# A change to a kernel

A Trainium2 kernel in raw Bass. Each change is traced through the code before it is run; then its result is given, and at the end why.

## The inputs

From the reference program:

~~~python
D_MODEL = 1024
BATCH = 1
SEQ = 256
DEPTH = 1
GRID_W = 64
CTX_LEN = 256
N_HEADS = 8
HEAD_DIM = 128
D_GDN = N_HEADS * HEAD_DIM
CONV_K = 5
GDN_CHUNK = 64
SGU_GROUPS = 8
SGU_GROUP_DIM = 128
D_SGU = SGU_GROUPS * SGU_GROUP_DIM
SGU_CHUNK = 128
ROWS_PER_CHUNK = SGU_CHUNK // GRID_W
N_EXPERT_GROUPS = 4
EXPERTS_PER_GROUP = 8
N_EXPERTS = N_EXPERT_GROUPS * EXPERTS_PER_GROUP
TOP_K = 2
D_EXPERT = 256
N_MOD = 6
EPS = 1e-6
COL_BETA = 3 * D_GDN
COL_A = COL_BETA + 2 * N_HEADS
COL_Z = COL_A + 2 * N_HEADS
COL_U = COL_Z + D_GDN
COL_V = COL_U + D_SGU
COL_GATE = COL_V + D_SGU
D_IN = COL_GATE + 2 * D_MODEL
DEPTH_2 = 2
N_AB = (DEPTH_2 + 1) // 2
N_C = DEPTH_2 // 2
A_HEADS = 8
A_KV_HEADS = 2
A_HEAD_DIM = 64
A_WIDTH = A_HEADS * A_HEAD_DIM
A_KV_WIDTH = A_KV_HEADS * A_HEAD_DIM
WINDOW = 128
Q_BLOCK = WINDOW
ROPE_BASE = 10000.0
B_WIDTH = D_MODEL // 2
CONV_W = 3
AB_IN_WIDTH = 2 * A_WIDTH + 2 * A_KV_WIDTH + 4 * B_WIDTH
AB_OUT_WIDTH = A_WIDTH + B_WIDTH
C_HEADS = 8
def setup_inputs(seed=0):
    out = dict(first_inputs(seed))
    for name, value in second_inputs(seed + 1).items():
        if name != "x":
            out[name + "_2"] = value
    return out
def setup_inputs(seed=0):
    import zlib
    import numpy as np
    out = dict(_drawn_inputs(seed))
    spreads = {}
    factors = {'ctx': 3.47,
     'c_ctx': 4.837,
     'gdn_norm_g': 3.363,
     'sgu_ln_g': 3.5,
     'sgu_ln_b': 8.0,
     'sgu_b': 3.494,
     'router_group_b': 45.946,
     'router_expert_b': 16.329,
     'ctx_2': 6.731,
     'b_ada_2': 3.404,
     'sink_ab_2': 64.0,
     'gnorm_c_2': 142.631}
    for name, (base, spread) in spreads.items():
        noise = np.random.default_rng([zlib.crc32(name.encode()), seed]).standard_normal(out[name].shape)
        drawn = base * np.exp(spread * noise) if base else spread * noise
        out[name] = __import__('jax').numpy.asarray(drawn.astype(out[name].dtype))
    for name, factor in factors.items():
        out[name] = (out[name] * factor).astype(out[name].dtype)
    return out
~~~

## The kernel

This version passes the check below. Parts that the changes do not touch are left out, as marked.

~~~python
import math
from contextlib import ExitStack
import numpy as np
import concourse.bass as bass
import concourse.mybir as mybir
F32 = mybir.dt.float32
I32 = mybir.dt.int32
ALU = mybir.AluOpType
ACT = mybir.ActivationFunctionType
AX = mybir.AxisListType
P = 128
D = 1024
KT = D // P
L = 256
TT = L // P
# ... lines 16 to 26 left out
GROUPS = 4
PER_GROUP = 8
N_EXPERTS = GROUPS * PER_GROUP
# ... lines 30 to 36 left out
ROUTER = GROUPS + N_EXPERTS
# ... lines 38 to 70 left out
    half = A_DIM // 4
# ... lines 72 to 101 left out
        self.ring, self.loaded, self.used = ring, loaded, used
# ... lines 103 to 122 left out
def build(nc, w, out, const_dram):
    _, parts, (small, ffn_end) = shape_constants()
    with ExitStack() as whole:
        def sem(name):
            return whole.enter_context(nc.semaphore(name))
# ... lines 128 to 139 left out
        ps = whole.enter_context(nc.psum_tensor("ps", [P, 8, 512], F32))
# ... lines 141 to 148 left out
        xs = sb(whole, "xs", [P, TT, D])
        high = whole.enter_context(ExitStack())
        stat = sb(whole, "stat", [P, 16])
        stream = Stream(ring, [sem(f"panel_loaded{i}") for i in range(RING)], [sem(f"panel_used{i}") for i in range(RING)])
        add = stream.panels.append
        def add_cols(src, cols, width=PANEL):
            add(lambda slot: [(src[:, :, cols:cols + width], slot[:, :, 0:width])])
        ktp = lambda a: a.rearrange("(kt p) n -> p kt n", p=P)
        pkt = lambda a: a.rearrange("(p kt) n -> p kt n", kt=KT)
        w_in, ada = ktp(w["w_in"][0]), pkt(w["ada_w"][0])
# ... lines 159 to 172 left out
        for i in range(6):
            merge.append(len(stream.panels))
            add_cols(ktp(w[("w_branch_a", "w_branch_b", "w_out")[i // 2]][0]), i % 2 * PANEL)
            ada2[0].append(len(stream.panels))
            add_cols(pkt(w["w_ada_2"][0]), i * PANEL)
# ... lines 178 to 181 left out
        for i in range(7):
            ab_in.append(len(stream.panels))
            add_cols(ktp(w["w_in_ab_2"][0]), i * PANEL, PANEL if i < 6 else HALF)
            if i < 6:
                ada2[1].append(len(stream.panels))
                add_cols(pkt(w["w_ada_2"][1]), i * PANEL)
        AB_OUT = len(stream.panels)
        for i in range(2):
            add_cols(ktp(w["w_out_ab_2"][0]), i * PANEL)
        C_IN = len(stream.panels)
        for i in (2, 3, 4, 5, 0, 1, 6, 7, 8, 9):
            add_cols(ktp(w["w_in_c_2"][0]), i * PANEL)
        C_OUT = len(stream.panels)
        for i in range(2):
            add_cols(ktp(w["w_out_c_2"][0]), i * PANEL)
# ... lines 197 to 216 left out
            sem = stage_sems(scope, prefix + "_")
# ... lines 218 to 250 left out
            sem = stage_sems(scope, name + "_")
            dot_x, mod_done, summed = sem("dot_x"), sem("mod_done"), sem("summed")
            loaded, c_loaded, c_ready = sem("loaded"), sem("c_loaded"), sem("c_ready")
# ... lines 254 to 299 left out
        def transpose_in(pe, bank, src, n, name=None):
# ... lines 301 to 303 left out
        def norm_modulate(eng, done, base, x, rstd, gm, shift, tmp, out_t):
            eng.scalar_tensor_tensor(out=tmp, in0=x, scalar=rstd, in1=gm, op0=ALU.mult, op1=ALU.mult).then_inc(done, 1)
            eng.wait_ge(done, base + 1)
            return eng.tensor_tensor(out_t, tmp, shift, ALU.add)
        eps = sb(whole, "eps", [P, 2])
        cact = sb(whole, "cact", [P, 4, KT])
        with ExitStack() as first:
# ... lines 311 to 321 left out
            with ExitStack() as scope:
# ... lines 323 to 331 left out
                def loads(sp, loaded):
# ... lines 333 to 335 left out
                    sp.dma_start(xs[:, :, :], w["x"][0].rearrange("(t p) d -> p t d", p=P)).then_inc(loaded, 16)
# ... lines 337 to 344 left out
                gm = sb(scope, "gm", [P, 2, D])
                tmp = sb(scope, "tmp", [P, 2, D])
                ssem = stage_sems(scope, "norm_")
                squares, std, rstd_done = ssem("squares"), ssem("std"), ssem("rstd")
                gm_done, x_steps, c_steps = ssem("gm"), ssem("x_steps"), ssem("c_steps")
                turned, moved_a, moved_v = ssem("turned"), ssem("moved_a"), ssem("moved_v")
                seqs = (xs, cs)
                with nc.Block() as block:
                    @block.scalar
                    def _(act):
                        for j in range(2):
                            for t in range(TT):
                                act.activation(hTx[:, 4 * (t % 2):4 * (t % 2) + 4].rearrange("p a b -> p (a b)"), seqs[j][:, t],
                                               ACT.Square, accum_out=stat[:, 2 * j + t:2 * j + t + 1]).then_inc(squares, 1)
                                act.wait_ge(squares, 2 * j + t + 1)
                        act.wait_ge(rstd_done, 1)
                        act.activation(stat[:, 4:8], stat[:, 4:8], ACT.Sqrt).then_inc(std, 1)
# ... lines 362 to 366 left out
                    def _(dve):
                        dve.wait_ge(squares, 4)
                        dve.tensor_scalar(stat[:, 4:8], stat[:, 0:4], 1.0 / D, EPS, ALU.mult, ALU.add).then_inc(rstd_done, 1)
                        for j in range(2):
                            dve.scalar_tensor_tensor(out=gm[:, j], in0=mix[:, j, 1], scalar=1.0, in1=gmix[:, :],
                                                     op0=ALU.add, op1=ALU.mult).then_inc(gm_done, 1)
                        dve.wait_ge(std, 1)
                        dve.reciprocal(stat[:, 8:12], stat[:, 4:8]).then_inc(rstd_done, 1)
                        dve.wait_ge(rstd_done, 2)
                        dve.wait_ge(gm_done, 2)
                        for t in range(TT):
                            norm_modulate(dve, x_steps, 2 * t, xs[:, t], stat[:, 8 + t:9 + t], gm[:, 0], mix[:, 0, 0],
                                          tmp[:, t], tmp[:, t]).then_inc(x_steps, 1)
                        norm_modulate(dve, x_steps, 2 * TT, cs[:, 1], stat[:, 11:12], gm[:, 1], mix[:, 1, 0], cs[:, 1], cs[:, 1]).then_inc(x_steps, 1)
# ... lines 381 to 385 left out
                    def _(pool):
# ... lines 387 to 391 left out
                        link(pool.tensor_scalar(cs[:, 0], cs[:, 0], stat[:, 10:11], None, ALU.mult))
                        link(pool.tensor_tensor(cs[:, 0], cs[:, 0], gm[:, 1], ALU.mult))
                        link(pool.tensor_tensor(cs[:, 0], cs[:, 0], mix[:, 1, 0], ALU.add))
                    @block.tensor
                    def _(pe):
                        pe.wait_ge(x_steps, 2 * TT + 2)
                        pe.wait_ge(c_steps, 3)
                        for kt in range(KT):
                            cols = slice(kt * P, kt * P + P)
                            transpose_in(pe, kt, lambda i: (cs, tmp)[i // TT][:, i % TT, cols], 2 * TT).then_inc(turned, 1)
# ... lines 402 to 414 left out
                loaded, proj, padded, conved, silued = ssem("loaded"), ssem("proj"), ssem("padded"), ssem("conved"), ssem("silued")
# ... lines 416 to 605 left out
            with ExitStack() as scope:
# ... lines 607 to 630 left out
                lows = [otok[:, 0], xs[:, 0]]
                sols = [otok[:, 1], xs[:, 1]]
                blocks = lambda a: a.rearrange("p (i j) -> p i j", j=BLK)
                low_dram = nc.dram_tensor("gdn_low", (2, NB, 2 * UNITS, BLK, BLK), F32, kind="Internal").ap()
                t_dram = nc.dram_tensor("gdn_t", (2, NB, 2 * UNITS, BLK, BLK), F32, kind="Internal").ap()
                tt_dram = nc.dram_tensor("gdn_tt", (2, NB, 2 * UNITS, BLK, BLK), F32, kind="Internal").ap()
# ... lines 637 to 1065 left out
            mods = sb(first, "mods", [P, 4, D])
# ... lines 1067 to 1070 left out
            with ExitStack() as scope:
# ... lines 1072 to 1085 left out
                loaded, turned, turned_copied, proj, moved = (ssem(n) for n in ("loaded", "turned", "turned_copied", "proj", "moved"))
                o_step, o_std, v_step, v_std, v_out = (ssem(n) for n in ("o_step", "o_std", "v_step", "v_std", "v_out"))
                bias_loaded = ssem("bias_loaded")
                dot, total, put = ada_side(scope, "rest", [(rest[k], [(cact[:, 0], mods[:, k // 2, k % 2 * PANEL:(k % 2 + 1) * PANEL])])
# ... lines 1090 to 1095 left out
                with nc.Block() as block:
                    @block.sync
                    def _(sp):
# ... lines 1099 to 1104 left out
                        for r in range(4):
                            sp.dma_start(mods[:, r], row_bcast(w["ada_b"][0, (2 + r) * D:(3 + r) * D])).then_inc(bias_loaded, 16)
# ... lines 1107 to 1235 left out
            with ExitStack() as scope:
# ... lines 1237 to 1246 left out
                with nc.Block() as block:
                    @block.sync
                    def _(sp):
                        sp.dma_start(xs[:, :, :], w["x"][0].rearrange("(t p) d -> p t d", p=P)).then_inc(x_loaded, 16)
# ... lines 1251 to 1284 left out
                    def _(dve):
# ... lines 1286 to 1302 left out
                        for i in range(2 * TT):
                            t, cols = i % TT, slice(i // TT * PANEL, i // TT * PANEL + PANEL)
                            dve.wait_ge(outed, i + 1)
                            dve.tensor_tensor(part_b[:, t, cols], ps[:, (4 + i) % BANKS], mods[:, 0, cols], ALU.mult).then_inc(scaled, 1)
                            dve.wait_ge(scaled, i + 1)
                            dve.wait_ge(x_loaded, 16)
                            dve.tensor_tensor(xs[:, t, cols], xs[:, t, cols], part_b[:, t, cols], ALU.add).then_inc(added, 1)
# ... lines 1310 to 1316 left out
            with ExitStack() as ffn:
# ... lines 1318 to 1324 left out
                h2 = otok
# ... lines 1326 to 1334 left out
                rounds = [("m", 0), ("m", 1), ("x", 0), ("m", 2), ("x", 1), ("m", 3), ("x", 2), ("m", 4), ("x", 3), ("m", 5), ("m", 6), ("m", 7)]
                assert sorted(rounds) == [("m", i) for i in range(N_EXPERTS // ROUND)] + [("x", i) for i in range(EXTRA // ROUND)]
                first_slot = lambda q: P * rounds[q][1] + (MAIN if rounds[q][0] == "x" else 0)
                n_loads = {"m": (2, 2, 2), "x": (2 * ROUND, 2 * ROUND, ROUND)}
                landed = lambda q, k: 16 * sum(n_loads[kind][k] for kind, _ in rounds[:q + 1])
                def load_up(sp, q, half, ids):
                    kind, i = rounds[q]
# ... lines 1342 to 1344 left out
                    if kind == "m":
                        for j, src in enumerate((w1, w3)):
                            sp.dma_start(dst[:, :, j], src[:, i * ROUND:(i + 1) * ROUND, rows]).then_inc(done, 16)
                    else:
                        for g in range(ROUND):
                            e, needed = ids[g]
                            for j, src in enumerate((w1, w3)):
                                sp.dma_start(dst[:, g, j], src[:, e, rows], cond=needed).then_inc(done, 16)
                def load_down(sp, q, ids):
                    kind, i = rounds[q]
                    if kind == "m":
                        for j, dst in enumerate((near[:, 0:SET // 2], far[:, SET:])):
                            e = i * ROUND + 2 * j
                            sp.dma_start(dst.rearrange("p (g n) -> p g n", g=2), w2[:, e:e + 2]).then_inc(c_in, 16)
                    else:
                        for g in range(ROUND):
                            e, needed = ids[g]
                            sp.dma_start(set_c(g), w2[:, e], cond=needed).then_inc(c_in, 16)
                with ExitStack() as scope:
                    grow = sb(scope, "grow", [P, D])
                    gm = sb(scope, "gm2", [P, D])
                    h2T = sb(scope, "h2T", [P, KT, L])
                    wide32 = lambda n: sb(scope, n, [P, TT, GROUPS, PER_GROUP])
                    full1, full2, either, rank, late = (wide32(n) for n in ("full1", "full2", "either", "rank", "late"))
                    row32 = lambda n: sb(scope, n, [P, N_EXPERTS])
                    count, windows, off, alt = (row32(n) for n in ("count", "windows", "off", "alt"))
                    more = sb(scope, "more", [P, N_EXPERTS, PER_GROUP - 1])
                    owner = sb(scope, "owner", [P, EXTRA, N_EXPERTS])
                    extra_f = sb(scope, "extra_f", [P, EXTRA + 1])
                    sqr = sb(scope, "sqr", [P, D])
                    wr = sb(scope, "wr", [P, KT, ROUTER])
                    br = sb(scope, "br", [P, ROUTER])
                    logits = sb(scope, "logits", [P, TT, ROUTER])
                    order = sb(scope, "order", [P, PER_GROUP])
                    one = lambda n, k: sb(scope, n, [P, TT, k])
                    gtop, gdiff, gexp, ghot, gprob = one("gtop", 1), one("gdiff", GROUPS), one("gexp", GROUPS), one("ghot", GROUPS), one("gprob", 1)
                    chosen = sb(scope, "chosen", [P, TT, GROUPS, PER_GROUP])
                    lin, top, hot1, hot2, tie = (one("lin", PER_GROUP), one("top", 1), one("hot1", PER_GROUP), one("hot2", PER_GROUP),
                                                 one("tie", PER_GROUP))
                    e2, w_1, w_2 = one("e2", 1), one("w_1", 1), one("w_2", 1)
                    ssem = stage_sems(scope, "route_")
                    loaded, squares, steps, std, turned, moved, routed, ge_done, e2_done, chain, ordered, chosen_done, ranked, gated, slotted, rowed = (
                        ssem(n) for n in ("loaded", "squares", "steps", "std", "turned", "moved", "routed", "ge_done", "e2_done", "chain", "ordered", "chosen_done",
                                          "ranked", "gated", "slotted", "rowed"))
                    with nc.Block() as block:
# ... lines 1390 to 1397 stand in the diff
                            sp.dma_start(slots[:, :], const_dram[:, at:at + n]).then_inc(loaded, 16)
                            at, n = parts["slot_col"]
                            sp.dma_start(slot_col[:, :], const_dram[:, at:at + n]).then_inc(loaded, 16)
                            load_up(sp, 0, 0, None)
                            load_up(sp, 0, 1, None)
                            load_down(sp, 0, None)
                        @block.gpsimd
                        def _(pool):
                            for i in range(PER_GROUP):
                                ins = pool.memset(order[:, i:i + 1], float(PER_GROUP - i))
                            ins.then_inc(ordered, 1)
                        @block.scalar
                        def _(act):
                            for t in range(TT):
                                if t:
                                    act.wait_ge(squares, t)
                                act.activation(sqr[:, :], xs[:, t], ACT.Square, accum_out=stat[:, t:t + 1]).then_inc(squares, 1)
                            act.wait_ge(steps, 1)
                            act.activation(stat[:, 2:4], stat[:, 2:4], ACT.Sqrt).then_inc(std, 1)
                            for i in range(4):
                                act.wait_ge(turned, i + 1)
                                act.copy(h2T[:, 2 * i:2 * i + 2], ps[:, i].rearrange("p (k t) -> p k t", k=2)).then_inc(moved, 1)
                            act.wait_ge(chain, 3)
                            act.activation(gexp[:, :, :], gdiff[:, :, :], ACT.Exp).then_inc(ge_done, 1)
                            act.wait_ge(chain, 17)
                            act.activation(e2[:, :, :], top[:, :, :], ACT.Exp).then_inc(e2_done, 1)
                            act.wait_ge(rowed, 1)
                            act.copy(gate_rows[:, :, :], ps[:, 6].rearrange("p (j t) -> p j t", j=TOP_K))
                            act.wait_ge(rowed, 2)
                            act.copy(slot_rows[:, :, :], ps[:, 7].rearrange("p (j t) -> p j t", j=TOP_K))
                        @block.tensor
                        def _(pe):
                            def rows_of(bank, columns):
                                for j, column in enumerate(columns):
                                    for t in range(TT):
                                        ins = pe.matmul(ps[:, bank, (TT * j + t) * P:(TT * j + t + 1) * P], column[:, t].to_broadcast([P, P]), ident,
                                                        start=True, stop=True)
                                ins.then_inc(rowed, 1)
                            pe.wait_ge(steps, 3 + 2 * TT)
                            for i in range(4):
                                transpose_in(pe, i, lambda m: h2[:, m % TT, (2 * i + m // TT) * P:(2 * i + m // TT + 1) * P], 4).then_inc(turned, 1)
                            pe.wait_ge(moved, 4)
                            pe.wait_ge(loaded, 112)
                            for t in range(TT):
                                for kt in range(KT):
                                    ins = pe.matmul(ps[:, 4, ROUTER * t:ROUTER * (t + 1)], h2T[:, kt, t * P:(t + 1) * P], wr[:, kt],
                                                    start=(kt == 0), stop=(kt == KT - 1))
                            ins.then_inc(routed, 1)
                            pe.wait_ge(chosen_done, 1)
                            flat = either[:, :, :, :].rearrange("p t g e -> p t (g e)")
                            pe.matmul(ps[:, 5, 0:N_EXPERTS], tri[:, 0], flat[:, 0], start=True, stop=True)
                            pe.matmul(ps[:, 5, N_EXPERTS:2 * N_EXPERTS], tri[:, 0], flat[:, 1], start=True, stop=False)
                            pe.matmul(ps[:, 5, N_EXPERTS:2 * N_EXPERTS], ones, flat[:, 0], start=False, stop=True)
                            pe.matmul(ps[:, 5, 2 * N_EXPERTS:3 * N_EXPERTS], ones, flat[:, 0], start=True, stop=False)
                            pe.matmul(ps[:, 5, 2 * N_EXPERTS:3 * N_EXPERTS], ones, flat[:, 1], start=False, stop=True).then_inc(ranked, 1)
                            pe.wait_ge(gated, 1)
                            rows_of(6, (w_1, w_2))
                            pe.wait_ge(slotted, TOP_K)
                            rows_of(7, slot_of)
                        @block.vector
                        def _(dve):
                            dve.wait_ge(squares, TT)
                            dve.tensor_scalar(stat[:, 2:4], stat[:, 0:2], 1.0 / D, EPS, ALU.mult, ALU.add).then_inc(steps, 1)
                            dve.wait_ge(loaded, 112)
                            dve.scalar_tensor_tensor(out=gm[:, :], in0=mods[:, 2], scalar=1.0, in1=grow[:, :], op0=ALU.add, op1=ALU.mult).then_inc(steps, 1)
                            dve.wait_ge(std, 1)
# ... lines 1464 to 1471 stand in the diff
                            dve.wait_ge(ordered, 1)
                            link(dve.tensor_tensor(logits[:, :, :], ps[:, 4, 0:TT * ROUTER].rearrange("p (t r) -> p t r", t=TT),
                                                   br[:, :].unsqueeze(1).to_broadcast([P, TT, ROUTER]), ALU.add))
                            group, expert = logits[:, :, 0:GROUPS], logits[:, :, GROUPS:].rearrange("p t (g e) -> p t g e", g=GROUPS)
                            link(dve.tensor_reduce(gtop[:, :, :], group, AX.X, ALU.max))
                            link(dve.tensor_tensor(gdiff[:, :, :], group, wide(gtop, GROUPS), ALU.subtract))
                            def first_top(hot, diff, n):
                                weights = order[:, PER_GROUP - n:].unsqueeze(1).to_broadcast([P, TT, n])
                                link(dve.tensor_scalar(hot, diff, 0.0, None, ALU.is_ge))
                                link(dve.tensor_tensor(hot, hot, weights, ALU.mult))
                                link(dve.tensor_reduce(gtop[:, :, :], hot, AX.X, ALU.max))
                                link(dve.tensor_tensor(hot, hot, wide(gtop, n), ALU.is_equal))
                            first_top(ghot[:, :, :], gdiff[:, :, :], GROUPS)
                            link(dve.tensor_tensor(chosen[:, :, :, :], expert, ghot[:, :, :].unsqueeze(3).to_broadcast([P, TT, GROUPS, PER_GROUP]),
                                                   ALU.mult))
                            link(dve.tensor_reduce(lin[:, :, :], chosen[:, :, :, :].rearrange("p t g e -> p t e g"), AX.X, ALU.add))
                            link(dve.tensor_reduce(top[:, :, :], lin[:, :, :], AX.X, ALU.max))
                            link(dve.tensor_tensor(lin[:, :, :], lin[:, :, :], wide(top, PER_GROUP), ALU.subtract))
                            first_top(hot1[:, :, :], lin[:, :, :], PER_GROUP)
                            link(dve.scalar_tensor_tensor(out=lin[:, :, :], in0=hot1[:, :, :], scalar=MASKED, in1=lin[:, :, :],
                                                          op0=ALU.mult, op1=ALU.add))
                            link(dve.tensor_reduce(top[:, :, :], lin[:, :, :], AX.X, ALU.max))
                            link(dve.tensor_tensor(tie[:, :, :], lin[:, :, :], wide(top, PER_GROUP), ALU.subtract))
                            first_top(hot2[:, :, :], tie[:, :, :], PER_GROUP)
                            over_groups = lambda a: a.unsqueeze(2).to_broadcast([P, TT, GROUPS, PER_GROUP])
                            group_hot = ghot[:, :, :].unsqueeze(3).to_broadcast([P, TT, GROUPS, PER_GROUP])
                            link(dve.tensor_tensor(full1[:, :, :, :], group_hot, over_groups(hot1[:, :, :]), ALU.mult))
                            link(dve.tensor_tensor(full2[:, :, :, :], group_hot, over_groups(hot2[:, :, :]), ALU.mult))
                            dve.tensor_tensor(either[:, :, :, :], full1[:, :, :, :], full2[:, :, :, :], ALU.add).then_inc(chosen_done, 1)
                            dve.wait_ge(ge_done, 1)
                            link(dve.tensor_reduce(gprob[:, :, :], gexp[:, :, :], AX.X, ALU.add))
                            link(dve.reciprocal(gprob[:, :, :], gprob[:, :, :]))
                            dve.wait_ge(e2_done, 1)
                            link(dve.tensor_scalar(w_1[:, :, :], e2[:, :, :], 1.0, None, ALU.add))
                            link(dve.reciprocal(w_1[:, :, :], w_1[:, :, :]))
                            link(dve.tensor_tensor(w_1[:, :, :], w_1[:, :, :], gprob[:, :, :], ALU.mult))
                            dve.tensor_tensor(w_2[:, :, :], w_1[:, :, :], e2[:, :, :], ALU.mult).then_inc(gated, 1)
                            dve.wait_ge(ranked, 1)
                            flat = lambda a: a[:, :, :, :].rearrange("p t g e -> p t (g e)")
                            link(dve.tensor_copy(flat(rank), ps[:, 5, 0:TT * N_EXPERTS].rearrange("p (t e) -> p t e", t=TT)))
                            link(dve.tensor_copy(count[:, :], ps[:, 5, TT * N_EXPERTS:(TT + 1) * N_EXPERTS]))
                            link(dve.tensor_tensor(more[:, :, :], count[:, :].unsqueeze(2).to_broadcast([P, N_EXPERTS, PER_GROUP - 1]),
                                                   slots[:, WIN:L:WIN].unsqueeze(1).to_broadcast([P, N_EXPERTS, PER_GROUP - 1]), ALU.is_gt))
                            link(dve.tensor_reduce(windows[:, :], more[:, :, :], AX.X, ALU.add))
                            link(dve.tensor_tensor_scan(off[:, :], ones[:, 0:N_EXPERTS], windows[:, :], 0.0, ALU.mult, ALU.add))
# ... lines 1517 to 1530 left out
                                                   slots[:, 0:EXTRA].unsqueeze(2).to_broadcast([P, EXTRA, N_EXPERTS]), ALU.is_le))
                            link(dve.tensor_reduce(extra_f[:, 0:EXTRA], owner[:, :, :], AX.X, ALU.add))
                            link(dve.tensor_scalar(extra_f[:, 0:EXTRA], extra_f[:, 0:EXTRA], float(N_EXPERTS - 1), None, ALU.min))
                            link(dve.tensor_copy(extra_f[:, EXTRA:], off[:, N_EXPERTS - 1:]))
                            link(dve.tensor_copy(extra_ids[:, :], extra_f[:, :]))
                with ExitStack() as scope:
                    pick = sb(scope, "pick", [P, 2, TT, P])
                    back = sb(scope, "back", [P, 2, L])
                    twice = sb(scope, "twice", [P, TOP_K, L])
                    silu1 = sb(scope, "silu1", [P, D_EXPERT])
                    hid = sb(scope, "hid", [P, D_EXPERT])
                    hidT = sb(scope, "hidT", [P, 2, P])
                    y = sb(scope, "y", [P, 2, D])
                    xg = hTx[:, :, :].rearrange("p k t -> p (k t)").rearrange("p (b k s) -> p b k s", b=2, k=KT)
                    ssem = stage_sems(scope, "moe_")
                    g_done, g_moved_a, g_moved_v, half_up, up_done, silu_done, hid_done, t_done, t_moved = (
                        ssem(n) for n in ("g_done", "g_moved_a", "g_moved_v", "half_up", "up_done", "silu_done", "hid_done", "t_done", "t_moved"))
                    d_done, y_moved_a, y_moved_v, c_done, hit, picked, doubled, backed = (
                        ssem(n) for n in ("d_done", "y_moved_a", "y_moved_v", "c_done", "hit", "picked", "doubled", "backed"))
                    N = len(rounds)
                    U_BANK, G_BANK, T_BANK, D_BANK = 4, 5, 7, 5
                    window = lambda g: slice(g * WIN, (g + 1) * WIN)
                    with nc.Block() as block:
                        @block.sync
                        def _(sp):
                            total = sp.value_load(extra_ids[0:1, EXTRA:], min_val=0, max_val=EXTRA)
                            for q in range(1, N):
                                kind, i = rounds[q]
                                ids = None
                                if kind == "x":
                                    ids = [(sp.value_load(extra_ids[0:1, x:x + 1], min_val=0, max_val=N_EXPERTS - 1), total > x)
                                           for x in range(i * ROUND, (i + 1) * ROUND)]
                                sp.wait_ge(half_up, q)
                                load_up(sp, q, 0, ids)
                                sp.wait_ge(up_done, q)
                                load_up(sp, q, 1, ids)
                                sp.wait_ge(d_done, 2 * q)
                                load_down(sp, q, ids)
                            sp.wait_ge(half_up, N)
                            assert ab_in[0] % RING == 1
                            stream.issue(sp, ab_in[0] + 2)
                            sp.wait_ge(d_done, 2 * N)
                            stream.issue(sp, ab_in[0] + 3)
                        @block.tensor
                        def _(pe):
# ... lines 1576 to 1586 stand in the diff
                                pe.wait_ge((a_in, b_in)[half], landed(q, half))
                                if half == 0:
                                    if q:
                                        pe.wait_ge(hid_done, q)
                                    pe.wait_ge(g_moved_a, q + 1)
                                else:
                                    pe.wait_ge(g_moved_v, q + 1)
                                weights = by_window((set_a, set_b)[half])
                                for k in range(KT // 2):
                                    for g in range(ROUND):
                                        ins = pe.matmul(ps[window(g), U_BANK].rearrange("p (w f) -> p w f", w=2), xg[:, q % 2, half * KT // 2 + k, window(g)], weights[:, g, :, k],
                                                        start=(half == 0 and k == 0), stop=(half == 1 and k == KT // 2 - 1))
                                ins.then_inc((half_up, up_done)[half], 1)
                            def turn(q):
                                pe.wait_ge(hid_done, q + 1)
                                if q:
                                    pe.wait_ge(t_moved, q)
                                for f in range(2):
                                    ins = pe.transpose(ps[:, T_BANK, f * P:(f + 1) * P], hid[:, f:D_EXPERT:2], ident)
                                ins.then_inc(t_done, 1)
                            def combine(q):
                                pe.wait_ge(backed, q + 1)
                                for t in range(TT):
                                    for half in range(2):
                                        pe.wait_ge((y_moved_a, y_moved_v)[half], q + 1)
                                        ins = pe.matmul(ps[:, 2 * t + half], back[:, q % 2, t * P:(t + 1) * P], y[:, q % 2, half * PANEL:(half + 1) * PANEL],
                                                        start=(q == 0), stop=(q == N - 1))
                                ins.then_inc(c_done, 1)
                            def down(q):
                                pe.wait_ge(c_in, landed(q, 2))
                                pe.wait_ge(t_moved, q + 1)
                                for half in range(2):
                                    if q + 1 < N:
                                        pe.wait_ge((g_moved_a, g_moved_v)[half], q + 2)
                                    else:
                                        pe.wait_ge((y_moved_a, y_moved_v)[half], q)
                                    for f in range(2):
                                        for g in range(ROUND):
                                            rows = set_c(g).rearrange("p (f n) -> p f n", f=2)
# ... lines 1626 to 1638 stand in the diff
                            combine(N - 1)
                        @block.scalar
                        def _(act):
                            def move_gathered(q):
                                act.wait_ge(g_done, 2 * q + 1)
                                if q >= 2:
                                    act.wait_ge(up_done, q - 1)
                                act.copy(xg[:, q % 2, 0:KT // 2], ps[:, G_BANK].rearrange("p (k s) -> p k s", k=KT // 2)).then_inc(g_moved_a, 1)
                            move_gathered(0)
                            for q in range(N):
                                act.wait_ge(up_done, q + 1)
                                if q:
                                    act.wait_ge(hid_done, q)
                                act.activation(silu1[:, :], ps[:, U_BANK, 0:D_EXPERT], ACT.Silu).then_inc(silu_done, 1)
                                if q + 1 < N:
                                    move_gathered(q + 1)
                                act.wait_ge(t_done, q + 1)
                                if q:
                                    act.wait_ge(d_done, 2 * q)
                                act.copy(hidT[:, :, :], ps[:, T_BANK, 0:2 * P].rearrange("p (f s) -> p f s", f=2)).then_inc(t_moved, 1)
                                act.wait_ge(d_done, 2 * q + 1)
                                if q >= 2:
                                    act.wait_ge(c_done, q - 1)
                                act.copy(y[:, q % 2, 0:PANEL], ps[:, D_BANK]).then_inc(y_moved_a, 1)
                        @block.vector
                        def _(dve):
                            def choose(q):
                                iota = slots[:, first_slot(q):first_slot(q) + P]
                                if q >= 2:
                                    dve.wait_ge(g_done, 2 * q - 2)
                                for t in range(TT):
                                    dve.tensor_scalar(pick[:, q % 2, t], iota, slot_of[1][:, t], None, ALU.is_equal).then_inc(hit, 1)
                                    dve.wait_ge(hit, TT * q + t + 1)
                                    dve.scalar_tensor_tensor(out=pick[:, q % 2, t], in0=iota, scalar=slot_of[0][:, t], in1=pick[:, q % 2, t],
                                                             op0=ALU.is_equal, op1=ALU.add).then_inc(picked, 1)
                            def give_back(q):
                                mine = slot_col[:, first_slot(q) // P:first_slot(q) // P + 1]
                                if q:
                                    dve.wait_ge(backed, q)
                                dve.scalar_tensor_tensor(out=twice[:, :, :], in0=slot_rows[:, :, :], scalar=mine, in1=gate_rows[:, :, :],
                                                         op0=ALU.is_equal, op1=ALU.mult).then_inc(doubled, 1)
                                dve.wait_ge(doubled, q + 1)
                                if q >= 2:
                                    dve.wait_ge(c_done, q - 1)
                                dve.tensor_tensor(back[:, q % 2], twice[:, 0], twice[:, 1], ALU.add).then_inc(backed, 1)
                            def move_gathered(q):
# ... lines 1685 to 1687 left out
                                dve.tensor_copy(xg[:, q % 2, KT // 2:], ps[:, G_BANK + 1].rearrange("p (k s) -> p k s", k=KT // 2)).then_inc(g_moved_v, 1)
# ... lines 1689 to 1705 left out
                with ExitStack() as scope:
# ... lines 1707 to 1710 left out
                    loaded, steps, squares, std = (ssem(n) for n in ("loaded", "steps", "squares", "std"))
                    with nc.Block() as block:
# ... lines 1713 to 1719 left out
                        def _(dve):
                            for t in range(TT):
                                dve.tensor_tensor(acc[:, t].rearrange("p (c n) -> p c n", c=2), ps[:, 2 * t:2 * t + 2],
                                                  mods[:, 3].rearrange("p (c n) -> p c n", c=2), ALU.mult).then_inc(steps, 1)
                                dve.wait_ge(steps, 2 * t + 1)
                                dve.tensor_tensor(xs[:, t], xs[:, t], acc[:, t], ALU.add).then_inc(steps, 1)
                            dve.wait_ge(squares, TT)
                            dve.tensor_scalar(stat[:, 2:4], stat[:, 0:2], 1.0 / D, EPS, ALU.mult, ALU.add).then_inc(steps, 1)
                            dve.wait_ge(std, 1)
                            dve.reciprocal(stat[:, 4:6], stat[:, 2:4]).then_inc(steps, 1)
                            dve.wait_ge(steps, 2 * TT + 2)
                            dve.wait_ge(loaded, 16)
                            for t in range(TT):
                                dve.scalar_tensor_tensor(out=xs[:, t], in0=xs[:, t], scalar=stat[:, 4 + t:5 + t], in1=grow[:, :],
                                                         op0=ALU.mult, op1=ALU.mult)
                        @block.scalar
                        def _(act):
                            for t in range(TT):
                                act.wait_ge(steps, 2 * t + 2)
                                if t:
                                    act.wait_ge(squares, t)
                                act.activation(sqr[:, :], xs[:, t], ACT.Square, accum_out=stat[:, t:t + 1]).then_inc(squares, 1)
                            act.wait_ge(steps, 2 * TT + 1)
                            act.activation(stat[:, 2:4], stat[:, 2:4], ACT.Sqrt).then_inc(std, 1)
        with ExitStack() as second:
# ... lines 1745 to 1750 left out
            def modulate_block(name, layer, load_ctx):
                with ExitStack() as scope:
# ... lines 1753 to 1756 left out
                        ssem(n) for n in ("loaded", "x_step", "c_step", "c_step_v", "turned", "moved_a", "moved_v"))
# ... lines 1758 to 1760 left out
                    with nc.Block() as block:
# ... lines 1762 to 1766 left out
                        def _(dve):
                            for t in range(TT):
                                dve.scalar_tensor_tensor(out=hx[:, t], in0=mod2_x[layer][:, 1], scalar=1.0, in1=xs[:, t],
# ... lines 1770 to 1795 left out
            def residual_block(name, layer, panel, lhs, targets, upto, store=None):
                with ExitStack() as scope:
# ... lines 1798 to 1803 left out
                    proj, scaled, added, stats, std, steps, mv_done, loaded, normed, stored = (
                        ssem(n) for n in ("proj", "scaled", "added", "stats", "std", "steps", "mv_done", "loaded", "normed", "stored"))
                    with nc.Block() as block:
# ... lines 1807 to 1828 left out
                        def _(dve):
                            for i in range(2 * n_t):
# ... lines 1831 to 1849 left out
                                dve.tensor_scalar(x, x, mv[:, t, 0:1], mv[:, t, 1:2], ALU.subtract, ALU.mult).then_inc(steps, 1)
                                dve.wait_ge(steps, 2 * t + 1)
                                dve.tensor_tensor(x, x, ln_rows[:, 0], ALU.mult).then_inc(steps, 1)
                                dve.wait_ge(steps, 2 * t + 2)
# ... lines 1854 to 1860 left out
            with ExitStack() as ab:
# ... lines 1862 to 1865 left out
                AT = 4
# ... lines 1867 to 1873 left out
                up = sb(ab, "up", [P, AT, 2, L + 2])
# ... lines 1875 to 1882 left out
                with ExitStack() as scope:
                    ssem = stage_sems(scope, "ab_")
                    loaded, turned, taps_done, zeroed, proj, moved_a, moved_v = (
                        ssem(n) for n in ("loaded", "turned", "taps_done", "zeroed", "proj", "moved_a", "moved_v"))
# ... lines 1887 to 1892 left out
                    with nc.Block() as block:
# ... lines 1894 to 1902 left out
                        def _(pool):
                            pool.memset(up[:, :, :, :], 0.0).then_inc(zeroed, 1)
# ... lines 1905 to 1938 left out
                        def _(act):
                            act.wait_ge(zeroed, 1)
                            for i, (name, j) in enumerate(pieces):
# ... lines 1942 to 1949 left out
                                elif name == "xb":
                                    ins = act.copy(up[:, j, :, 1:1 + L], seqs(bank))
# ... lines 1952 to 1957 left out
                        def _(dve):
# ... lines 1959 to 1965 left out
                            for i, (name, j) in enumerate(pieces):
                                if on_dve[i]:
# ... lines 1968 to 1971 left out
                                    part = up[:, j, :, 1:1 + L]
# ... lines 1973 to 1979 left out
                with ExitStack() as scope:
# ... lines 1981 to 1986 left out
                    with nc.Block() as block:
# ... lines 1988 to 2002 left out
                        def _(dve):
# ... lines 2004 to 2013 left out
                            for j in range(AT):
                                for c in range(3):
                                    src = up[:, j, :, c:c + L]
# ... lines 2017 to 2030 left out
                with ExitStack() as scope:
                    BUF = 3
                    s_buf = up[:, :, :, :].rearrange("p j s t -> p (j s t)")[:, 0:BUF * 2 * L].rearrange("p (b k) -> p b k", b=BUF)
# ... lines 2034 to 2144 left out
            targets = [(cs[:, t], mod2_c[0][:, 2]) for t in range(TT)] + [(xs[:, t], mod2_x[0][:, 2]) for t in range(TT)]
# ... lines 2146 to 2153 left out
            with ExitStack() as rec:
# ... lines 2155 to 2430 left out
                with ExitStack() as scope:
# ... lines 2432 to 2435 left out
                    loaded, squared, steps, std, scaled, gained, gated, turned, moved = (
                        ssem(n) for n in ("loaded", "squared", "steps", "std", "scaled", "gained", "gated", "turned", "moved"))
                    per_head = lambda a: a.rearrange("p t (h c) -> p (t h) c", h=H)
                    with nc.Block() as block:
# ... lines 2440 to 2443 left out
                        def _(act):
                            act.activation(sq[:, :, :], otok, ACT.Square).then_inc(squared, 1)
                            act.wait_ge(steps, 1)
# ... lines 2447 to 2451 left out
                        def _(dve):
                            dve.wait_ge(squared, 1)
                            dve.tensor_reduce(rms[:, :], per_head(sq[:, :, :]), AX.X, ALU.add).then_inc(steps, 1)
                            dve.wait_ge(std, 1)
                            dve.reciprocal(rms[:, :], rms[:, :]).then_inc(steps, 1)
                            dve.wait_ge(steps, 2)
# ... lines 2458 to 2475 left out
                residual_block("res1", 1, C_OUT, lambda i, kt: yT[:, kt, i * P:(i + 1) * P], [(xs[:, t], gate1[:, :]) for t in range(TT)], END,
                               store=lambda t: out[0, t * P:(t + 1) * P, :])
_INS = ["x", "c", "ctx", "c_ctx", "ada_w", "ada_b", "norm_mix_g", "w_in", "conv_w", "a_log", "dt_bias",
        "gdn_norm_g", "sgu_ln_g", "sgu_ln_b", "sgu_w", "sgu_b", "w_branch_a", "w_branch_b", "w_out",
        "norm_ffn_g", "router_group_w", "router_group_b", "router_expert_w", "router_expert_b",
# ... lines 2481 to 2483 left out
def kernel(**inputs):
# ... lines 2485 to 2488 left out
    for name in _INS:
        a = np.ascontiguousarray(inputs[name])
        arrays["in_" + name] = a
        w[name] = nc.dram_tensor("in_" + name, a.shape, mybir.dt.from_np(a.dtype), kind="ExternalInput").ap()
    table = shape_constants()[0]
    arrays["shape_constants"] = table
    consts = nc.dram_tensor("shape_constants", table.shape, F32, kind="ExternalInput").ap()
    out = nc.dram_tensor("out", (1, L, D), F32, kind="ExternalOutput").ap()
# ... lines 2497 to 2499 left out
~~~

## The check

Each version is built for the chip and then run in the instruction-level simulator with its race detector on. The run must end, and the outputs must be finite and agree with the reference within bounds. A version can fail by a data race, a semaphore race, a deadlock, NaN or inf, wrong values, a read of memory that it has not written, or a refusal by the build. The simulator fills memory that was never written with NaN and refuses most reads of bytes that still belong to an earlier tile. The race detector takes semaphore waits and drains, with what follows from them, as order. Queue order serves between TensorE's matmuls and transposes, except in the row-tile case below; on another engine it does not order a compute instruction's write after an earlier compute instruction's read, whatever the distance. It also counts as data races, when nothing orders them, two engines on one PSUM bank and 32-partition quadrant, reads included; two matmuls from different row tiles of one tiling mode into one bank and quadrant; and two Pool instructions in which different Q7 cores both read or both write the same 16 partitions, the cores being counted from each operand's start partition. A wait on an engine's compute instruction covers its earlier compute instructions. Most reads of SBUF or PSUM bytes last written under another tensor's name are refused, padding included.

## Change 1, to the kernel above

~~~diff
--- before.py
+++ after.py
@@ -1390,8 +1390,8 @@
                         @block.sync
                         def _(sp):
                             sp.dma_start(grow[:, :], row_bcast(w["norm_ffn_g"][0])).then_inc(loaded, 16)
-                            sp.dma_start(wr[:, :, 0:GROUPS], ktp(w["router_group_w"][0])).then_inc(loaded, 16)
-                            sp.dma_start(wr[:, :, GROUPS:], ktp(w["router_expert_w"][0])).then_inc(loaded, 16)
+                            sp.dma_start(wr[:, :, 0:GROUPS], pkt(w["router_group_w"][0])).then_inc(loaded, 16)
+                            sp.dma_start(wr[:, :, GROUPS:], pkt(w["router_expert_w"][0])).then_inc(loaded, 16)
                             sp.dma_start(br[:, 0:GROUPS], row_bcast(w["router_group_b"][0])).then_inc(loaded, 16)
                             sp.dma_start(br[:, GROUPS:], row_bcast(w["router_expert_b"][0])).then_inc(loaded, 16)
                             at, n = parts["slots"]
@@ -1464,8 +1464,12 @@
                             dve.reciprocal(stat[:, 4:6], stat[:, 2:4]).then_inc(steps, 1)
                             dve.wait_ge(steps, 3)
                             for t in range(TT):
-                                norm_modulate(dve, steps, 3 + 2 * t, xs[:, t], stat[:, 4 + t:5 + t], gm[:, :], mods[:, 1],
-                                              h2[:, t], h2[:, t]).then_inc(steps, 1)
+                                by_kt = lambda a: a.rearrange("p (c k) -> p c k", k=KT)
+                                tmp = h2T[:, t * KT // TT:(t + 1) * KT // TT].rearrange("p k t -> p (k t)")
+                                dve.scalar_tensor_tensor(out=tmp, in0=xs[:, t], scalar=stat[:, 4 + t:5 + t], in1=gm[:, :],
+                                                         op0=ALU.mult, op1=ALU.mult).then_inc(steps, 1)
+                                dve.wait_ge(steps, 3 + 2 * t + 1)
+                                dve.tensor_tensor(h2[:, t].rearrange("p (k c) -> p c k", k=KT), by_kt(tmp), by_kt(mods[:, 1]), ALU.add).then_inc(steps, 1)
                             link = chained(dve, chain)
                             wide = lambda a, n: a[:, :, :].to_broadcast([P, TT, n])
                             dve.wait_ge(routed, 1)
@@ -1576,11 +1580,13 @@
                             def gather(q):
                                 pe.wait_ge(picked, TT * (q + 1))
                                 for half in range(2):
+                                    if q:
+                                        pe.wait_ge((g_moved_a, g_moved_v)[half], q)
                                     if q >= 2:
                                         pe.wait_ge((y_moved_a, y_moved_v)[half], q - 1)
                                     for kt in range(half * KT // 2, (half + 1) * KT // 2):
                                         for t in range(TT):
-                                            ins = pe.matmul(ps[:, G_BANK + half, kt % 4 * P:(kt % 4 + 1) * P], h2[:, t].rearrange("p (c k) -> p k c", k=KT)[:, kt],
+                                            ins = pe.matmul(ps[:, G_BANK + half, kt % 4 * P:(kt % 4 + 1) * P], h2[:, t, kt * P:(kt + 1) * P],
                                                             pick[:, q % 2, t], start=(t == 0), stop=(t == TT - 1))
                                     ins.then_inc(g_done, 1)
                             def up(q, half):
@@ -1626,13 +1632,17 @@
                                             ins = pe.matmul(ps[window(g), D_BANK + half], hidT[:, f, window(g)], rows[:, f, half * PANEL:(half + 1) * PANEL],
                                                             start=(f == 0), stop=(f == 1))
                                     ins.then_inc(d_done, 1)
+                            early = [kind == "x" for kind, _ in rounds] + [False]
                             gather(0)
                             for q in range(N):
-                                up(q, 0)
-                                up(q, 1)
+                                if not early[q]:
+                                    up(q, 0)
                                 if q + 1 < N:
                                     gather(q + 1)
+                                up(q, 1)
                                 turn(q)
+                                if early[q + 1]:
+                                    up(q + 1, 0)
                                 if q:
                                     combine(q - 1)
                                 down(q)
~~~

### Trace

1. The hunks, in order.
 - Hunk 1: the two `wr` loads take `pkt` in place of `ktp`. Touches `wr[:, :, 0:4]`, `wr[:, :, 4:36]`, semaphore `loaded`.
 - Hunk 2: `norm_modulate` is opened up. The product goes to `tmp`, a view of `h2T`; the sum goes to a permuted view of `h2` (`otok`). Touches `steps` 4 to 7.
 - Hunk 3: `gather` adds waits on `g_moved_a`/`g_moved_v` and reads `h2[:, t, kt*P:(kt+1)*P]`. Touches banks 5 and 6.
 - Hunk 4: `early` is added; `gather(q+1)` moves ahead of `up(q, 1)`; `up(q+1, 0)` of "x" rounds moves ahead of `combine(q-1)` and `down(q)`. Touches bank 4, `half_up`, `a_in`, `g_moved_a`, `hid_done`.

2. Hunk 2, the layout. The output view `"p (k c) -> p c k"` with k=8 is [128, 128, 8], with strides 1 for c and 128 for k. The inputs, viewed `"p (c k) -> p c k"`, have the same shape with strides 8 and 1. So column k*128+c of `h2` holds model feature c*8+k. Column 0 holds feature 0, column 1 feature 8, column 128 feature 1, column 1023 (k=7, c=127) feature 1023. It is a full permutation, so every byte of `h2[:, t]` is written.

3. Hunks 1 and 2 together: do router rows match? `transpose_in` takes `h2[..., (2*i + m//TT)*P : ...+P]`, so block kt becomes `h2T[:, kt]` with feature c*8+kt on partition c. `pkt` is `"(p kt) n -> p kt n"`, so `wr[p, kt]` is weight row p*8+kt. They agree. With `ktp` they would have disagreed, so the two hunks belong together. Source and destination of each load are [128, 8, 4] and [128, 8, 32], and the number of `loaded` increments is unchanged, so `wait_ge(loaded, 112)` keeps its meaning. The summation order of the logits changes only by rounding.

4. Hunk 3, the operand. The old read at kt took columns c*8+kt of the unpermuted `h2`, which is feature c*8+kt. The new read takes columns kt*128+c, again feature c*8+kt. `xg[c, kt, slot]` therefore has the same contents, and the expert weights need no change. The stationary operand stays [128, 128], now with unit step.

5. Hunk 2, `tmp` inside `h2T`. `h2T` is [128, 8, 256]. For t=0 the slice is kt 0:4, for t=1 it is 4:8, each 4*256 = 1024 elements and contiguous, as the rearrange needs. The two slices are disjoint. Who else touches `h2T` in the meantime? The `act.copy(h2T[:, 2*i:2*i+2], ...)` waits `turned >= i+1`; PE's first transpose waits `steps >= 3 + 2*TT` = 7. The last read of `tmp` is the instruction that raises `steps` to 7, so the overwrite is ordered after it through DVE, PE and ACT. `tmp` is read under the name that wrote it. No race here.

6. Hunk 2, counts. `steps` is 1 after the statistic, 2 after `gm`, 3 after the reciprocal, and `wait_ge(steps, 3)` precedes the loop. At t=0 the product makes 4, the wait asks 3+0+1 = 4, the sum makes 5. At t=1 the product makes 6, the wait asks 6, the sum makes 7. The Trainium skill's Vector page warns that the pipeline drain does not make a same-engine read-after-write safe; the wait between product and sum supplies the order. All operands are fp32 SBUF at partition 0, two tensor inputs each, so the different-quadrant condition does not arise. The sum is no longer in place, so its reordered write overlaps no input.

7. Hunk 4, how often each `up` runs. `rounds` has "x" at q = 2, 4, 6, 8, so `early` is true there and false at 0 and at index 12. At q=0: `up(0,0)`, `gather(1)`, `up(0,1)`, `turn(0)`, `down(0)`. At q=1: `up(1,0)`, `gather(2)`, `up(1,1)`, `turn(1)`, `up(2,0)`, `combine(0)`, `down(1)`. At q=2: `gather(3)`, `up(2,1)`, and so on. At q=11: `up(11,0)`, `up(11,1)`, `turn`; `early[12]` is False. Each half runs once, in ascending q, so `half_up` and `up_done` still reach q+1 with round q.

8. Does an early `up(2,0)` overwrite bank 4 while round 1 is still read? It waits `hid_done >= 2`, which `turn(1)` has also waited for. `hid` of round 1 follows `silu1`, and the next silu cannot start until `up_done` 3. The DVE line producing `hid` is left out; the same `hid_done` wait guarded this bank before. Between halves 0 and 1 of `up(2)`, PE writes banks 0 to 3 (`combine`), 5 and 6 (`down`, `gather`). The PSUM page says a starting matmul clears bits only over its own bank and quadrants, so the open group in bank 4 keeps its bits. `start` remains on half 0, k=0 only.

9. Does the early half deadlock on its weights? `up(2,0)` waits `a_in >= landed(2,0)`. SP issues that load in iteration 2, after `half_up >= 2` (from `up(1,0)`), and after iteration 1, whose last wait is `d_done >= 2` (from `down(0)`). Both precede on PE. For q+1=8: iteration 8 needs `half_up` 8 from `up(7,0)`, iteration 7 needs `d_done` 14 from `down(6)`. Both precede. `set_a` is refilled for round 3 only after `half_up >= 3`, when `up(2,0)` has finished. The load comes without any dependence on `down(1)`.

10. Its other input: `g_moved_a >= 3` comes from ACT's `move_gathered(2)` in its trip 1, after `up_done >= 2` and the silu. `up(1,1)` and `gather(2)` are both before `up(2,0)` on PE, so ACT gets there. Its xg wait, `up_done >= 1`, is met too.

11. `gather(q+1)` ahead of `up(q,1)`: banks 5 and 6. Before `gather(2)` their last users were `down(0)` and the y copies; the waits are `g_moved >= 2` and `y_moved >= 1`. `down(0)` itself waited `g_moved >= 2`. For `gather(1)` there is no `down` yet, and the removed cover (`up(0,1)` waiting `g_moved_v >= 1` first) is replaced by the new `g_moved >= 1`. So a bank is not rewritten under its reader. ACT's y copy of trip q-1 needs `d_done` 2q-1 and `c_done` q-2, both earlier on PE. `xg` is double-buffered: `move_gathered(q+1)` writes the slot that `up(q-1)` read, guarded on ACT by `up_done >= q`.

12. Can `gather(q+1)` wait on something that needs `up(q,1)`? It needs `picked >= 2*(q+2)`. `choose(q+1)` itself waits for another engine only with `g_done >= 2*q`, which `gather(q-1)` supplies. A cycle would need the DVE loop to place `choose(q+1)` or the y copy of round q-1 behind `hid` of round q. That loop's order is among the left-out lines; nothing printed puts them so. `choose` has two `pick` slots and a guard two rounds back, which fits selection running ahead. This stays the one uncertainty.

13. Forecast. Layout, weights, `tmp` lifetime, bank 4 and banks 5/6 all close. The riskiest new access is the early write of bank 4, closed by `pe.wait_ge(hid_done, q)` inside `up`; the move of `gather` is closed for its banks by the added `g_moved` waits. The remaining chance is a deadlock through the unseen DVE order. The version is expected to pass.

Verdict before the run: it passes the check (chance of passing: 85 in 100).

### Result

The version passed the check. It also gave the right result on a Trainium2 chip.

## Why change 1 passed

A near version failed with a data race:

~~~text
PsumBankConflict: PSUM bank conflict (core 0): PE WRITE(ps) and the earlier DVE READ(ps) both use PSUM bank 6, partitions 0-31, and nothing orders them: the earlier instruction is DVE instruction #766 and engine PE is only synchronized with DVE instructions through #765.
Prior Instruction I-7191 : DVE TensorCopy wait:S[moe_g_done]>=2 out=[dt.float32@hTx_set+512:[[2048, 128], [1, 512]]] in=[dt.float32@ps_set+3072:[[4096, 128], [1, 512]]]  update:S[moe_g_moved_v]++1
[cut]
~~~

From that version to this one:

~~~diff
--- before.py
+++ after.py
@@ -1581,4 +1581,6 @@
                                 pe.wait_ge(picked, TT * (q + 1))
                                 for half in range(2):
+                                    if q:
+                                        pe.wait_ge((g_moved_a, g_moved_v)[half], q)
                                     if q >= 2:
                                         pe.wait_ge((y_moved_a, y_moved_v)[half], q - 1)
~~~

The weakest place is the new order in the PE loop. `gather(q + 1)` now comes before `up(q, 1)`, and `up(q, 1)` held `pe.wait_ge(g_moved_v, q + 1)`, the wait that protected bank 6 in the kernel before the change.

At q = 0, `gather(1)` rewrites banks 5 and 6. The `y_moved` wait does not apply, since it starts at q >= 2, and `up(0, 0)` has waited only for `g_moved_a` >= 1. The line that keeps bank 6 right is `pe.wait_ge((g_moved_a, g_moved_v)[half], q)`: with q = 1 and half 1 it asks for `g_moved_v` >= 1.

The near version lacked exactly that wait. Its message names a DVE TensorCopy that waits `moe_g_done` >= 2 and increments `moe_g_moved_v`, so it is the first copy out of `G_BANK + 1`, against a PE write in bank 6. The PE write is likely `gather(1)`, half 1.

For later trips, `down` had already waited for the copies of the preceding gather: `down(0)` waits for `g_moved` >= 2 before `gather(2)`.

The deciding rule is that two engines on one PSUM bank and quadrant need an order, reads included. The message and the Trainium skill's PSUM page both give it, and on the chip the page makes it a hardware error.

The trace in hindsight. The forecast was right. Step 11 decided it: it named the removed cover, `up(0,1)` waiting for `g_moved_v` >= 1, and found its replacement in the new wait. Step 12 rested on the left-out order of the DVE loop; the run ended, which settles that no deadlock lies there. Step 8 rested in part on the left-out DVE line that makes `hid`; the pass settles that bank 4 is not rewritten under a reader in the simulator.

To carry over. When a matmul group that refills a PSUM bank is moved ahead of another group, list the waits the other group performed, and check on the first trips that the bank's last reader is still waited for, since guards with `if q >= 2` do not cover them.
